# A change to a kernel

A Trainium2 kernel in Tile. Each change is traced through the code before it is run; then its result is given, and at the end why.

## The inputs

From the reference program:

~~~python
D_MODEL = 2048
BATCH = 1
SEQ = 256
DEPTH = 1
HEAD_DIM = 128
ATTN_WIDTH = D_MODEL // 2
ATTN_HEADS = ATTN_WIDTH // HEAD_DIM
CONV_WIDTH = D_MODEL - ATTN_WIDTH
CONV_GROUPS = CONV_WIDTH // HEAD_DIM
MIX_WIDTH = ATTN_WIDTH + CONV_WIDTH
IN_WIDTH = 3 * ATTN_WIDTH + 2 * CONV_WIDTH
DILATED_PATTERNS = ((128, 1), (512, 4), (2048, 16))
CONV_KERNEL = 31
D_FF = 5632
ROPE_THETA = 10000.0
NORM_EPS = 1e-6
N_MOD = 9
MASK_VALUE = -1e30
kernel_name = "hybrid_dilated_attn_conformer_conv_macaron"
_first_inputs = setup_inputs
_narrow_inputs = setup_inputs
~~~

The reference program's inputs, by name, type and shape:

~~~text
x: float32 [1, 256, 2048]
c: float32 [1, 2048]
w_ada: float32 [1, 2048, 18432]
b_ada: float32 [1, 18432]
ffn1_pre_g: float32 [1, 2048]
ffn1_w_gate: float32 [1, 2048, 5632]
ffn1_w_up: float32 [1, 2048, 5632]
ffn1_w_down: float32 [1, 5632, 2048]
ffn1_post_g: float32 [1, 2048]
mix_pre_g: float32 [1, 2048]
w_in: float32 [1, 2048, 5120]
conv_w: float32 [1, 31, 1024]
conv_b: float32 [1, 1024]
conv_ln_g: float32 [1, 1024]
conv_ln_b: float32 [1, 1024]
attn_out_g: float32 [1, 1024]
conv_out_g: float32 [1, 1024]
w_out: float32 [1, 2048, 2048]
mix_post_g: float32 [1, 2048]
ffn2_pre_g: float32 [1, 2048]
ffn2_w_gate: float32 [1, 2048, 5632]
ffn2_w_up: float32 [1, 2048, 5632]
ffn2_w_down: float32 [1, 5632, 2048]
ffn2_post_g: float32 [1, 2048]
~~~

## The kernel

This version passes the check below.

~~~python
from contextlib import ExitStack
import numpy as np
import concourse.bass as bass
import concourse.tile as tile
from concourse import mybir
from concourse._compat import with_exitstack
F32 = mybir.dt.float32
F32R = mybir.dt.float32r
AF = mybir.ActivationFunctionType
ALU = mybir.AluOpType
AX = mybir.AxisListType
PSUM = bass.MemoryType.PSUM
P = 128
D = 2048
S = 256
NT = S // P
F = 5632
NK = D // P
BLK = 512
HD = 128
HEADS = 8
HB = 4
AW = 1024
CW = 1024
NCT = CW // P
TAPS = 31
PAD = TAPS // 2
EPS = 1e-6
CH = 2
MW = 1024
HEAD = 4
TAIL = 4
JF = 4
CRATE = 1.8
LRATE = 0.72
MRATE = 0.8
RD = 2
AD = 2
UD = 1
RAW = 7
HILO = 4
SLOT = 4 * (S + 2 * PAD)
STAGES1 = ((0, 4), (4, 8), (8, 12), (12, 16))
STAGES2 = ((0, 4), (4, 10), (10, 16))
@with_exitstack
def encoder_layer(ctx, tc, a, consts, out):
    nc = tc.nc
    keep = ctx.enter_context(tc.tile_pool(name="keep", bufs=1))
    wpool = ctx.enter_context(tc.tile_pool(name="wpool", bufs=HILO))
    mpool = ctx.enter_context(tc.tile_pool(name="mpool", bufs=2))
    work = ctx.enter_context(tc.tile_pool(name="work", bufs=1))
    psum = ctx.enter_context(tc.tile_pool(name="psum", bufs=3 * NT, space=PSUM))
    tpsum = ctx.enter_context(tc.tile_pool(name="tpsum", bufs=2, space=PSUM))
    def f32(t):
        return t.bitcast(F32)
    def tr_ps(name):
        return tpsum.tile([P, 512], F32, tag="tr", name=name)
    def mm_ps(name):
        return [psum.tile([P, BLK], F32, tag="mm", name=f"{name}_t{t}") for t in range(NT)]
    def small(name, n, dt=F32):
        return work.tile([P, n], dt, tag="small", bufs=12, name=name)
    def junk(name):
        return work.tile([P, BLK], F32, tag="junk", name=name)
    lanes = []
    def lane(gen, rate):
        entry = [gen, rate, 0.0]
        lanes.append(entry)
        return entry
    def step(entry):
        try:
            next(entry[0])
        except StopIteration:
            lanes.remove(entry)
    later = []
    def defer(chunks, fn):
        later.append([chunks, fn])
    def tick():
        for entry in list(later):
            entry[0] -= 1
            if entry[0] <= 0:
                later.remove(entry)
                entry[1]()
        for entry in list(lanes):
            entry[2] += entry[1]
            while entry[2] >= 1.0 and entry in lanes:
                entry[2] -= 1.0
                step(entry)
    def drain(entry):
        while entry in lanes:
            step(entry)
    def drain_all():
        for entry in list(lanes):
            drain(entry)
    ident = keep.tile([P, P], F32, name="ident")
    crow = work.tile([NK, P], F32, tag="rows", name="crow")
    nc.scalar.dma_start(crow, a["c"].rearrange("o (j p) -> (o j) p", p=P))
    nc.scalar.dma_start(ident, consts["ident"])
    ones = keep.tile([P, P], F32, name="ones")
    nc.vector.memset(ones, 1.0)
    mhalf = keep.tile([P, 1], F32, name="mhalf")
    nc.vector.memset(mhalf, -0.5)
    cact = keep.tile([P, NK], F32, name="cact")
    ps = tr_ps("ps_c")
    nc.tensor.transpose(ps[:, :NK], crow, ident[:NK, :NK])
    nc.scalar.activation(cact, ps[:, :NK], AF.Silu)
    pcols = {}
    def load_cols(names, i):
        rows = work.tile([P, P], F32, tag="rows", name=f"rows{i}")
        at = 0
        for name in names:
            n = a[name].shape[1] // P
            nc.gpsimd.dma_start(rows[at:at + n, :], a[name].rearrange("o (j p) -> (o j) p", p=P))
            pcols[name] = (at, n, i)
            at += n
        prm = keep.tile([P, sum(a[n].shape[1] for n in names) // P], F32, name=f"prm{i}")
        ps = tr_ps(f"ps_prm{i}")
        nc.tensor.transpose(ps[:, :at], rows[:at, :], ident[:at, :at])
        nc.scalar.copy(prm[:, :at], ps[:, :at])
        pcols[i] = prm
    def pcol(name, j=None):
        o, n, i = pcols[name]
        prm = pcols[i]
        return prm[:, o:o + n] if j is None else prm[:, o + j:o + j + 1]
    x = keep.tile([P, NT, D], F32, name="x")
    w_ada = a["w_ada"]
    b_ada = a["b_ada"]
    def mod_sum(vs, c0, n):
        both = mpool.tile([P, MW], F32, tag="acc", name=f"acc{vs[0]}_{c0}")
        nc.gpsimd.memset(both, 0.0)
        accs = []
        for m, v in enumerate(vs):
            n0 = v * D + c0
            acc = both[:, m * n:(m + 1) * n]
            nc.gpsimd.dma_start(acc[0:1, :], b_ada[0:1, n0:n0 + n])
            accs.append(acc)
        kt = CH * BLK // n
        for j0 in range(0, NK, kt):
            ws = []
            for v in vs:
                n0 = v * D + c0
                raw = wpool.tile([P, CH, BLK], F32, tag="raw", bufs=RAW, name=f"ada{v}_{c0}_{j0}")
                w = raw.rearrange("p a b -> p (a b)").rearrange("p (j n) -> p j n", n=n)
                nc.sync.dma_start(w, w_ada[j0 * P:(j0 + kt) * P, n0:n0 + n].rearrange(
                    "(j p) n -> p j n", p=P))
                ws.append(w)
            for j in range(kt):
                for w, acc in zip(ws, accs):
                    nc.vector.scalar_tensor_tensor(acc, w[:, j, :], cact[:, j0 + j:j0 + j + 1], acc,
                                                   op0=ALU.mult, op1=ALU.add)
            for v in vs:
                yield
        return accs
    def mod_cols(vs, dsts, c0, n):
        accs = yield from mod_sum(vs, c0, n)
        for v, dst, acc in zip(vs, dsts, accs):
            for m in range(0, n, BLK):
                nj = min(BLK, n - m) // P
                ps = tr_ps(f"psc{v}_{c0 + m}")
                for j in range(nj):
                    nc.tensor.transpose(ps[:, j * P:(j + 1) * P], acc[:, m + j * P:m + (j + 1) * P],
                                        ident)
                jk = junk(f"jc{v}_{c0 + m}")
                for j in range(nj):
                    d = (c0 + m) // P + j
                    nc.scalar.activation(jk[:, :P], ps[:, j * P:(j + 1) * P], AF.Copy,
                                         accum_out=dst[:, d:d + 1])
    def affine_tiles(i):
        return (keep.tile([P, NK], F32, name=f"A{i}"), keep.tile([P, NK], F32, name=f"B{i}"))
    def mod_affine(vsh, vsc, gname, A, B, c0, n):
        if 2 * n <= MW:
            yield from mod_cols((vsc, vsh), (A, B), c0, n)
        else:
            yield from mod_cols((vsc,), (A,), c0, n)
            yield from mod_cols((vsh,), (B,), c0, n)
        j0, j1 = c0 // P, (c0 + n) // P
        nc.vector.scalar_tensor_tensor(A[:, j0:j1], A[:, j0:j1], 1.0, pcol(gname)[:, j0:j1],
                                       op0=ALU.add, op1=ALU.mult)
    def mod_gate(v, gname, factor, gc):
        for c0 in range(0, D, MW):
            yield from mod_cols((v,), (gc,), c0, MW)
        nc.vector.scalar_tensor_tensor(gc, gc, factor, pcol(gname), op0=ALU.mult, op1=ALU.mult)
    def gate_tile(gc, i):
        G = [slot(f"a{p}4", [P, NT, BLK], f"G{i}{p}") for p in "hl"]
        for n in range(0, D, BLK):
            ps = tr_ps(f"psg{i}_{n}")
            for j in range(BLK // P):
                g = gc[:, n // P + j:n // P + j + 1]
                nc.tensor.matmul(ps[:, j * P:(j + 1) * P], g.to_broadcast([P, P]), ident,
                                 start=True, stop=True)
            nc.scalar.copy(G[n // MW][:, n % MW // BLK, :], ps)
        return G
    def slot(tag, shape, name, dt=F32):
        n = int(np.prod(shape[1:]))
        t = work.tile([P, SLOT if tag in ("ah5", "al5") else 4 * S], dt, tag=tag, name=name)[:, :n]
        if len(shape) == 3:
            t = t.rearrange("p (a b) -> p a b", b=shape[2])
        elif len(shape) == 4:
            t = t.rearrange("p (a b c) -> p a b c", b=shape[2], c=shape[3])
        return t
    class Parts:
        def __init__(self, base, tag, slots):
            self.base, self.tag, self.hi, self.lo = base, tag, [], []
            for i in slots:
                self.add(i)
        def add(self, i):
            self.put(len(self.hi), f"{self.tag}h{i}", f"{self.tag}l{i}")
        def put(self, n, hi, lo):
            for parts, tag, p in ((self.hi, hi, "h"), (self.lo, lo, "l")):
                parts.extend([None] * (n + 1 - len(parts)))
                parts[n] = slot(tag, [P, 4, S], f"{self.base}{p}{n}", F32R)
        def h(self, k, n=1):
            return self.hi[k // 4][:, k % 4:k % 4 + n, :]
        def l(self, k, n=1):
            return self.lo[k // 4][:, k % 4:k % 4 + n, :]
    def wchunk(w, r0, kt, cols, name):
        raw = wpool.tile([P, CH, BLK], F32, tag="raw", bufs=RAW, name=f"raw_{name}")
        hi = wpool.tile([P, CH, BLK], F32R, tag="hi", name=f"hi_{name}")
        lo = wpool.tile([P, CH, BLK], F32R, tag="lo", name=f"lo_{name}")
        r, h, l = raw[:, :kt, :], hi[:, :kt, :], lo[:, :kt, :]
        n = BLK // len(cols)
        for m, n0 in enumerate(cols):
            nc.sync.dma_start(r[:, :, m * n:(m + 1) * n],
                              w[r0:r0 + kt * P, n0:n0 + n].rearrange("(j p) n -> p j n", p=P))
        nc.scalar.copy(h, r)
        nc.vector.tensor_tensor(l, r, f32(h), op=ALU.subtract)
        return h, l
    class Group:
        def __init__(self, ps, xT, w, k0, nk, n0, name, first=True, last=True, kx=0):
            self.ps, self.xT, self.w, self.k0, self.nk, self.name = ps, xT, w, k0, nk, name
            self.cols = n0 if isinstance(n0, tuple) else (n0,)
            self.first, self.last, self.kx = first, last, kx
            self.chunks = -(-nk // CH)
        def load(self, c):
            kt = min(CH, self.nk - c * CH)
            return wchunk(self.w, (self.k0 + c * CH) * P, kt, self.cols, f"{self.name}_{c}")
        def products(self, c, t, hl):
            ts = slice(t * P, (t + 1) * P)
            o = self.ps[t]
            for j in range(min(CH, self.nk - c * CH)):
                k = c * CH + j
                xh = self.xT.h(self.kx + k)[:, 0, ts]
                xl = self.xT.l(self.kx + k)[:, 0, ts]
                h, l = hl[0][:, j, :], hl[1][:, j, :]
                nc.tensor.matmul(o, xh, h, start=self.first and k == 0, stop=False)
                nc.tensor.matmul(o, xh, l, start=False, stop=False)
                nc.tensor.matmul(o, xl, h, start=False, stop=self.last and k == self.nk - 1)
    def in_step(work):
        hls = [g.load(c) for g, c in work]
        for t in range(NT):
            for (g, c), hl in zip(work, hls):
                g.products(c, t, hl)
        for _ in work:
            tick()
    def group(*args, head=0, tail=0, **kw):
        g = Group(*args, **kw)
        head = min(head, g.chunks - tail)
        mid = range(head, g.chunks - tail)
        for cs in (range(head), *([c] for c in mid), range(g.chunks - tail, g.chunks)):
            in_step([(g, c) for c in cs])
    def square_sum(src, dst, name):
        nc.scalar.activation(junk(name)[:, :src.shape[-1]], src, AF.Square, accum_out=dst)
    def rstd_parts(ssp, n, name, act=False):
        k = ssp.shape[-1]
        ms, r = small(f"s_{name}", 1), small(name, 1)
        if act:
            nc.scalar.activation(junk(f"j_{name}")[:, :k], ssp, AF.Copy, scale=1.0 / n, bias=EPS / k,
                                 accum_out=ms)
        else:
            nc.vector.tensor_reduce(ms, ssp, axis=AX.X, op=ALU.add)
            nc.vector.tensor_scalar(ms, ms, 1.0 / n, EPS, op0=ALU.mult, op1=ALU.add)
        nc.gpsimd.tensor_tensor(r, ms, mhalf, op=ALU.pow)
        return r
    def diag_of(r, name, act=False):
        d = work.tile([P, P], F32, tag="diag", bufs=2, name=name)
        if act:
            nc.scalar.activation(d, ident, AF.Copy, scale=r)
        else:
            nc.vector.tensor_scalar(d, ident, r, None, op0=ALU.mult)
        return d
    def split_to(dst, k, n, src, ts=slice(0, S)):
        hi, lo = dst.h(k, n)[:, :, ts], dst.l(k, n)[:, :, ts]
        nc.scalar.copy(hi, src)
        nc.vector.tensor_tensor(lo, src, f32(hi), op=ALU.subtract)
    def pre_norm(hT, dg, A, B, j0, j1, i, t0=0, t1=NT):
        n = (t1 - t0) * P
        for j in range(j0, j1, 2):
            ps = tr_ps(f"pst{i}_{j}_{t0}")
            hf = work.tile([P, 2, S], F32, tag="hf", bufs=2, name=f"hf{i}_{j}_{t0}")
            h = hf[:, :, :n]
            for jj in range(2):
                o = ps[:, jj * S:jj * S + n]
                for t in range(t0, t1):
                    nc.tensor.matmul(o[:, (t - t0) * P:(t - t0 + 1) * P],
                                     x[:, t, (j + jj) * P:(j + jj + 1) * P], dg[t],
                                     start=True, stop=True)
                nc.scalar.activation(h[:, jj, :], o, AF.Identity,
                                     bias=B[:, j + jj:j + jj + 1], scale=A[:, j + jj:j + jj + 1])
            split_to(hT, j, 2, h, slice(t0 * P, t1 * P))
    def transposed(src, ps, n=2):
        for jj in range(n):
            for t in range(NT):
                nc.tensor.transpose(ps[:, jj * S + t * P:jj * S + (t + 1) * P],
                                    src[:, t, jj * P:(jj + 1) * P], ident)
        return ps.rearrange("p (j s) -> p j s", s=S)
    def post_block(f, ssp, G, t, db):
        square_sum(f[db][:, t, :], ssp[:, t * 4 + db:t * 4 + db + 1], "jp")
        nc.vector.tensor_tensor(f[db][:, t, :], f[db][:, t, :], G[db // 2][:, db % 2, :],
                                op=ALU.mult)
    def f_tiles(i, tags=("fs0", "fs1", "fs2", "fs3")):
        return [slot(tag, [P, NT, BLK], f"f{i}_{db}") for db, tag in enumerate(tags)]
    def post_rstd(ssp, i, t):
        return rstd_parts(ssp[:, t * 4:(t + 1) * 4], D, f"pr{i}_{t}")
    def post_add(f, r, i, t):
        sx = small(f"sx{i}_{t}", 4)
        for db in range(4):
            xs = x[:, t, db * BLK:(db + 1) * BLK]
            nc.vector.scalar_tensor_tensor(xs, f[db][:, t, :], r, xs, op0=ALU.mult, op1=ALU.add)
            square_sum(xs, sx[:, db:db + 1], "jx")
        return diag_of(rstd_parts(sx, D, f"r{i}_{t}"), f"dg{i}_{t}")
    def next_norm(f, ssp, A, B, j1, i):
        hT = Parts(f"h{i}", "h", range(4))
        jh = min(HEAD * CH, j1)
        dg = [post_add(f, post_rstd(ssp, i, 0), i, 0)]
        pre_norm(hT, dg, A, B, 0, JF, i, 0, 1)
        dg.append(post_add(f, post_rstd(ssp, i, 1), i, 1))
        pre_norm(hT, dg, A, B, JF, jh, i, 0, 1)
        pre_norm(hT, dg, A, B, 0, jh, i, 1, 2)
        pre_norm(hT, dg, A, B, jh, j1, i)
        return hT, dg
    def act_out(aT, i, gs, pu, name):
        k0 = 4 * len(aT.hi)
        ac = work.tile([P, NT, BLK], F32, tag="ac", name=f"ac{name}")
        for t in range(NT):
            nc.vector.tensor_tensor(ac[:, t, :], pu[t], gs[:, t, :], op=ALU.mult)
        def turn(q):
            src = transposed(ac[:, :, q * 256:(q + 1) * 256], tr_ps(f"pa{name}_{q}"))
            split_to(aT, k0 + 2 * q, 2, src)
        aT.add(i)
        defer(AD, lambda: turn(0))
        defer(AD + 1, lambda: turn(1))
    def gs_tile(name):
        return work.tile([P, NT, BLK], F32, tag="gs", name=f"gs{name}")
    def ffn_up(aT, slot_i, hT, wg, wu, b, i):
        pg = mm_ps(f"pg{i}_{b}")
        group(pg, hT, wg, 0, NK, b * BLK, f"g{i}_{b}")
        gs = gs_tile(f"{i}_{b}")
        for t in range(NT):
            nc.scalar.activation(gs[:, t, :], pg[t], AF.Silu)
        pu = mm_ps(f"pu{i}_{b}")
        group(pu, hT, wu, 0, NK, b * BLK, f"u{i}_{b}")
        act_out(aT, slot_i, gs, pu, f"{i}_{b}")
    def ffn_down(f, aT, wd, ba, bb, th, G, ssp, i):
        for db in range(4):
            pd = mm_ps(f"pd{i}_{th}_{db}")
            group(pd, aT, wd, ba * 4, (bb - ba) * 4, db * BLK, f"d{i}_{th}_{db}",
                  tail=TAIL if th == 1 and db == 3 else 0)
            for t in range(NT):
                if th == 0:
                    nc.scalar.copy(f[db][:, t, :], pd[t])
                else:
                    nc.vector.tensor_tensor(f[db][:, t, :], pd[t], f[db][:, t, :], op=ALU.add)
                if th == 1:
                    post_block(f, ssp, G, t, db)
    ROUNDS = ((0, 6, (0, 1, 2, 3, 4, 5)), (6, 11, (0, 1, 2, 3, 5)))
    def ffn_start(hT, wg, wu, i, stages, mods_of, norm_of, last_lane, begin=None):
        nb = ROUNDS[0][1]
        aT = Parts(f"a{i}_0", "a", ())
        sums = {}
        for b in range(nb):
            for n, w in enumerate("gu"):
                sums[w, b] = slot(f"a{'hl'[n]}{b}" if b < 4 else f"fs{2 * (b - 4) + n}",
                                  [P, NT, BLK], f"sum{w}{i}_{b}")
        def open_group(w, b, s, ka, kb, ps, first=True, last=True):
            wt = wg if w == "g" else wu
            return Group(ps, hT, wt, ka, kb - ka, b * BLK, f"{w}{i}_{b}_{s}_{ka}", kx=ka,
                         first=first, last=last)
        def run(g):
            for c in range(g.chunks):
                in_step([(g, c)])
        order = [(w, b) for b in range(nb) for w in "gu"]
        for s, (k0, k1) in enumerate(stages):
            begun, ahead = {}, 0
            if s == 0 and begin:
                begun, ahead = begin(open_group, run, order)
            nxt = None
            if s + 1 < len(stages):
                nxt = lane(mods_of(s + 1), 4 * (stages[s + 1][1] - k1) / (nb * (k1 - k0) - 2 - ahead))
            else:
                lane(*last_lane)
            for w, b in order:
                if nxt is not None and (w, b) == order[-1]:
                    drain(nxt)
                    norm_of(s + 1)
                ps, ka = begun.get((w, b), (None, k0))
                if ps is None:
                    ps = mm_ps(f"p{w}{i}_{b}_{s}")
                if ka < k1:
                    run(open_group(w, b, s, ka, k1, ps, first=ka == k0))
                dst = sums[w, b]
                for t in range(NT):
                    if s == 0:
                        nc.scalar.copy(dst[:, t, :], ps[t])
                    else:
                        nc.vector.tensor_tensor(dst[:, t, :], ps[t], dst[:, t, :], op=ALU.add)
                if s + 1 == len(stages):
                    if w == "g":
                        gs = gs_tile(f"{i}_{b}")
                        for t in range(NT):
                            nc.scalar.activation(gs[:, t, :], dst[:, t, :], AF.Silu)
                    else:
                        act_out(aT, ROUNDS[0][2][b], gs, [dst[:, t, :] for t in range(NT)], f"{i}_{b}")
        return aT
    def ffn_rest(hT, aT, wg, wu, wd, gate, i):
        for th, (ba, bb, slots) in enumerate(ROUNDS):
            if th > 0:
                aT = Parts(f"a{i}_{th}", "a", ())
                for b in range(ba, bb):
                    ffn_up(aT, slots[b - ba], hT, wg, wu, b, i)
            else:
                f = f_tiles(i)
                ssp = small(f"ssp{i}", 8)
            G = gate() if th == 1 else None
            ffn_down(f, aT, wd, ba, bb, th, G, ssp, i)
        return f, ssp
    A1, B1 = affine_tiles(1)
    A2, B2 = affine_tiles(2)
    A3, B3 = affine_tiles(3)
    def stage_mods(vsh, vsc, gname, A, B, k0, k1):
        while k0 < k1:
            n = min(BLK // P, k1 - k0)
            yield from mod_affine(vsh, vsc, gname, A, B, k0 * P, n * P)
            k0 += n
    def ffn1_mods(s):
        return stage_mods(0, 1, "ffn1_pre_g", A1, B1, *STAGES1[s])
    def ffn2_mods(s):
        return stage_mods(6, 7, "ffn2_pre_g", A3, B3, *STAGES2[s])
    sx = [small(f"sx0_{t}", 4) for t in range(NT)]
    first = ffn1_mods(0)
    for n in range(4 * STAGES1[0][1]):
        next(first)
        if n % 2 == 1 and n < 8:
            db = n // 2
            for t in range(NT):
                xs = x[:, t, db * BLK:(db + 1) * BLK]
                nc.sync.dma_start(xs, a["x"][t * P:(t + 1) * P, db * BLK:(db + 1) * BLK])
                square_sum(xs, sx[t][:, db:db + 1], "jx")
        if n == 0:
            load_cols(("ffn1_pre_g", "mix_pre_g", "ffn2_pre_g", "ffn1_post_g", "mix_post_g",
                       "ffn2_post_g"), 0)
    dg = [diag_of(rstd_parts(sx[t], D, f"r0_{t}", act=True), f"dg0_{t}", act=True) for t in range(NT)]
    for _ in first:
        pass
    hT = Parts("h1", "h", range(4))
    pre_norm(hT, dg, A1, B1, *STAGES1[0], "1_0")
    def begin2(open_group, run, order):
        gs, k1 = {}, STAGES2[0][1]
        for w, b in order[:2]:
            ps = mm_ps(f"p{w}2_{b}_0")
            gs[w, b] = open_group(w, b, 0, 0, k1, ps)
        in_step([(g, c) for g in gs.values() for c in range(g.chunks)])
        return {k: (g.ps, k1) for k, g in gs.items()}, k1
    load_cols(("conv_b", "conv_ln_g", "conv_ln_b", "attn_out_g", "conv_out_g"), 1)
    g1, g2, g3 = [keep.tile([P, NK], F32, name=f"gc{i}") for i in (1, 2, 3)]
    def later_mods():
        yield from mod_gate(2, "ffn1_post_g", 0.5, g1)
        for c0 in range(0, D, MW):
            yield from mod_affine(3, 4, "mix_pre_g", A2, B2, c0, MW)
        yield from mod_gate(5, "mix_post_g", 1.0, g2)
    aT = ffn_start(hT, a["ffn1_w_gate"], a["ffn1_w_up"], 1, STAGES1, ffn1_mods,
                   lambda s: pre_norm(hT, dg, A1, B1, *STAGES1[s], f"1_{s}"),
                   (later_mods(), LRATE))
    f, ssp = ffn_rest(hT, aT, a["ffn1_w_gate"], a["ffn1_w_up"], a["ffn1_w_down"],
                      lambda: gate_tile(g1, 1), 1)
    drain_all()
    hT, dg = next_norm(f, ssp, A2, B2, NK, 2)
    w_in = a["w_in"]
    cos = work.tile([P, NT, HD // 2], F32, name="cos")
    sin = work.tile([P, NT, 2, HD // 2], F32, name="sin")
    lnc = work.tile([P, NT, S], F32, name="lnc")
    nc.sync.dma_start(cos, consts["cos"].rearrange("(t p) h -> p t h", p=P))
    nc.sync.dma_start(sin, consts["sin"].rearrange("(t p) (r h) -> p t r h", p=P, r=2))
    nc.sync.dma_start(lnc, consts["lnc"].rearrange("(t p) k -> p t k", p=P))
    cw = work.tile([P, NCT, TAPS], F32, name="cw")
    cwr = work.tile([TAPS, CW], F32, tag="gs", name="cwr")
    nc.sync.dma_start(cwr, a["conv_w"])
    for ct in range(NCT):
        ps = tr_ps(f"pcw{ct}")
        nc.tensor.transpose(ps[:, :TAPS], cwr[:, ct * P:(ct + 1) * P], ident[:TAPS, :TAPS])
        nc.scalar.copy(cw[:, ct, :], ps[:, :TAPS])
    UW = S + 2 * PAD
    uT = [slot(f"a{p}5", [P, 4, UW], f"uT{p}") for p in "hl"]
    co = [slot(f"ah{i}", [P, 4, S], f"co{i}") for i in range(2)]
    attn = [slot(f"ah{2 + i}", [P, NT, BLK], f"attn{i}") for i in range(2)]
    for u in uT:
        nc.gpsimd.memset(u[:, :, :PAD], 0.0)
        nc.gpsimd.memset(u[:, :, PAD + S:], 0.0)
    def in_group(o, name, head=0):
        ps = mm_ps(f"p{name}")
        group(ps, hT, w_in, 0, NK, o, name, head=head)
        return ps
    def conv():
        for ct in range(0, NCT, 2):
            for k in range(TAPS):
                for c in (ct, ct + 1):
                    d = co[c // 4][:, c % 4, :]
                    src = uT[c // 4][:, c % 4, k:k + S]
                    w = cw[:, c, k:k + 1]
                    if k == 0:
                        nc.vector.tensor_scalar(d, src, w, pcol("conv_b", c), op0=ALU.mult,
                                                op1=ALU.add)
                    else:
                        nc.vector.scalar_tensor_tensor(d, src, w, d, op0=ALU.mult, op1=ALU.add)
                yield
    def rope_T(pt, name, tag):
        src = [p.rearrange("p (h r e) -> p h r e", h=HB, r=2) for p in pt]
        ra = gs_tile(f"ra_{name}")
        rb = work.tile([P, NT, BLK], F32, tag="ac", name=f"rb_{name}")
        rav = ra.rearrange("p t (h r e) -> p t h r e", h=HB, r=2)
        rbv = rb.rearrange("p t (h r e) -> p t h r e", h=HB, r=2)
        c = [cos[:, t, None, None, :].to_broadcast([P, HB, 2, HD // 2]) for t in range(NT)]
        for t in range(NT):
            nc.vector.tensor_tensor(rav[:, t], src[t], c[t], op=ALU.mult)
            for r in range(2):
                sg = sin[:, t, r, None, :].to_broadcast([P, HB, HD // 2])
                nc.vector.tensor_tensor(rbv[:, t, :, r, :], src[t][:, :, 1 - r, :], sg, op=ALU.mult)
            nc.gpsimd.tensor_tensor(ra[:, t, :], ra[:, t, :], rb[:, t, :], op=ALU.add)
        T = slot(tag, [P, HB, S], f"T{name}")
        def turn(q):
            pst = transposed(ra[:, :, q * 256:(q + 1) * 256], tr_ps(f"prt_{name}_{q}"))
            nc.scalar.copy(T[:, 2 * q:2 * q + 2, :], pst)
        defer(RD, lambda: turn(0))
        defer(RD + 1, lambda: turn(1))
        return T
    scale = HD ** -0.5
    v_of = {}
    sa = small("sa", 4)
    def attention(hb, qT, kT):
        eTs = [slot(f"al{2 + i}", [P, 2, NT, S], f"eT{hb}_{i}") for i in range(2)]
        sms, zs = {}, {}
        def scores(h):
            pss = tr_ps(f"pss{hb}_{h}")
            for t in range(NT):
                nc.tensor.matmul(pss[:, t * S:(t + 1) * S], qT[:, h, t * P:(t + 1) * P], kT[:, h, :],
                                 start=True, stop=True)
            sm = work.tile([P, NT, S], F32, tag="hf", bufs=2, name=f"sm{hb}_{h}")
            nc.vector.scalar_tensor_tensor(sm, pss.rearrange("p (t k) -> p t k", k=S), scale, lnc,
                                           op0=ALU.mult, op1=ALU.add)
            nmx = small(f"nmx{hb}_{h}", NT)
            nc.vector.tensor_reduce(nmx, sm, axis=AX.X, op=ALU.max, negate=True)
            z = work.tile([P, NT], F32, tag="z", bufs=5, name=f"z{hb}_{h}")
            for t in range(NT):
                nc.scalar.activation(sm[:, t, :], sm[:, t, :], AF.Exp, bias=nmx[:, t:t + 1], scale=1.0,
                                     accum_out=z[:, t:t + 1])
            nc.vector.reciprocal(z, z)
            sms[h], zs[h] = sm, z
        def turn(h):
            pse = tr_ps(f"pse{hb}_{h}")
            for kt in range(NT):
                for t in range(NT):
                    nc.tensor.transpose(pse[:, kt * S + t * P:kt * S + (t + 1) * P],
                                        sms[h][:, t, kt * P:(kt + 1) * P], ident)
            nc.scalar.copy(eTs[h // 2][:, h % 2], pse.rearrange("p (k s) -> p k s", s=S))
        def output(h):
            eT, v = eTs[h // 2][:, h % 2], v_of[hb]
            pso = tr_ps(f"pso{hb}_{h}")
            for t in range(NT):
                for kt in range(NT):
                    nc.tensor.matmul(pso[:, t * HD:(t + 1) * HD], eT[:, kt, t * P:(t + 1) * P],
                                     v[:, kt, h * HD:(h + 1) * HD], start=(kt == 0), stop=(kt == NT - 1))
            for t in range(NT):
                nc.scalar.activation(attn[hb][:, t, h * HD:(h + 1) * HD], pso[:, t * HD:(t + 1) * HD],
                                     AF.Copy, scale=zs[h][:, t:t + 1])
        for _ in range(RD + 1):
            yield
        for n in range(HB + 1):
            if n < HB:
                scores(n)
                yield
            if n > 0:
                turn(n - 1)
                yield
        while hb not in v_of:
            yield
        for h in range(HB):
            output(h)
            yield
        for t in range(NT):
            square_sum(attn[hb][:, t, :], sa[:, t * 2 + hb:t * 2 + hb + 1], "ja")
    mT = Parts("m", "h", ())
    def attn_parts(hb, hi, lo):
        mT.put(hb, hi, lo)
        for q in range(2):
            k = hb * 4 + 2 * q
            src = transposed(attn[hb][:, :, q * 256:(q + 1) * 256], tr_ps(f"pma{k}"))
            h = work.tile([P, 2, S], F32, tag="hf", bufs=2, name=f"hfm_{k}")
            for jj in range(2):
                nc.scalar.activation(h[:, jj, :], src[:, jj, :], AF.Copy,
                                     scale=pcol("attn_out_g", k + jj))
            split_to(mT, k, 2, h)
            yield
    def heads(hb):
        qT = rope_T(in_group(hb * BLK, f"q{hb}"), f"q{hb}", f"fs{2 * hb}")
        kT = rope_T(in_group(AW + hb * BLK, f"k{hb}"), f"k{hb}", f"fs{2 * hb + 1}")
        def chain():
            yield from attention(hb, qT, kT)
            yield
            yield from attn_parts(hb, *(("fs0", "fs1") if hb == 0 else ("hh1", "hl1")))
        att = chain()
        if hb == 1:
            att = lane(att, 1.0)
        pv = in_group(2 * AW + hb * BLK, f"v{hb}")
        v = slot(f"al{hb}", [P, NT, BLK], f"v{hb}")
        for t in range(NT):
            nc.scalar.copy(v[:, t, :], pv[t])
        v_of[hb] = v
        return att
    def chan_sum(src, name):
        ps = tr_ps(name)
        for ct in range(NCT):
            nc.tensor.matmul(ps[:, :S], ones, src(ct), start=(ct == 0), stop=(ct == NCT - 1))
        return ps[:, :S]
    def co_at(ct):
        return co[ct // 4][:, ct % 4, :]
    def rstd_cols(ps, n, name):
        rep = work.tile([P, S], F32, tag="ln", name=f"rep{name}")
        nc.scalar.activation(rep, ps, AF.Copy, scale=1.0 / n, bias=EPS)
        yield
        pt = tr_ps(f"pt{name}")
        for t in range(NT):
            nc.tensor.transpose(pt[:, t * P:(t + 1) * P], rep[:, t * P:(t + 1) * P], ident)
        r = small(f"rc{name}", NT)
        nc.vector.tensor_copy(r, pt.rearrange("p (t s) -> p t s", s=P)[:, :NT, 0])
        nc.gpsimd.tensor_tensor(r, r, mhalf.to_broadcast([P, NT]), op=ALU.pow)
        return r
    def layer_norm():
        sqt = [slot(f"a{p}5", [P, 4, S], f"sq{p}") for p in "hl"]
        def sq(ct):
            return sqt[ct // 4][:, ct % 4, :]
        mu = work.tile([P, S], F32, tag="ln", name="mu")
        nc.scalar.activation(mu, chan_sum(co_at, "psmu"), AF.Copy, scale=1.0 / CW)
        yield
        for ct in range(NCT):
            nc.vector.tensor_tensor(co_at(ct), co_at(ct), mu, op=ALU.subtract)
            nc.scalar.activation(sq(ct), co_at(ct), AF.Square)
            if ct % 4 == 3:
                yield
        yield
        rl = yield from rstd_cols(chan_sum(sq, "psvar"), CW, "l")
        yield
        ps = tr_ps("psrl")
        for t in range(NT):
            nc.tensor.matmul(ps[:, t * P:(t + 1) * P], rl[:, t:t + 1].to_broadcast([P, P]), ident,
                             start=True, stop=True)
        rlr = work.tile([P, S], F32, tag="ln", name="rlr")
        nc.scalar.copy(rlr, ps[:, :S])
        yield
        for ct in range(NCT):
            c = co_at(ct)
            nc.vector.tensor_tensor(c, c, rlr, op=ALU.mult)
            nc.scalar.activation(c, c, AF.Silu, bias=pcol("conv_ln_b", ct),
                                 scale=pcol("conv_ln_g", ct))
            if ct % 2 == 1:
                yield
        for ct in range(0, NCT, 2):
            if ct % 4 == 0:
                mT.put(2 + ct // 4, f"hh{2 + ct // 4}", f"hl{2 + ct // 4}")
            h = work.tile([P, 2, S], F32, tag="hf", bufs=2, name=f"hfc_{ct}")
            for jj in range(2):
                nc.scalar.activation(sq(ct + jj), co_at(ct + jj), AF.Square)
                nc.vector.tensor_scalar(h[:, jj, :], co_at(ct + jj), pcol("conv_out_g", ct + jj), None,
                                        op0=ALU.mult)
            split_to(mT, 8 + ct, 2, h)
            yield
        rc["conv"] = yield from rstd_cols(chan_sum(sq, "pscr"), CW, "c")
    def conv_chain():
        yield from conv()
        conv_entry[1] = 1.0
        while 1 not in v_of:
            yield
        yield from layer_norm()
    rc = {}
    QC = BLK // 2
    conv_entry = None
    for g in range(CW // QC):
        ps = in_group((3 * AW + g * QC, 3 * AW + CW + g * QC), f"c{g}", head=HEAD if g == 0 else 0)
        gs = gs_tile(f"c{g}")
        ac = work.tile([P, NT, BLK], F32, tag="ac", name=f"cac{g}")
        for t in range(NT):
            nc.scalar.activation(gs[:, t, :QC], ps[t][:, QC:], AF.Sigmoid)
            nc.vector.tensor_tensor(ac[:, t, :QC], ps[t][:, :QC], gs[:, t, :QC], op=ALU.mult)
        def turn(g=g, ac=ac):
            nonlocal conv_entry
            src = transposed(ac[:, :, :QC], tr_ps(f"pcu{g}"))
            c = 2 * (g % 2)
            nc.scalar.copy(uT[g // 2][:, c:c + 2, PAD:PAD + S], src)
            if g == 0:
                conv_entry = lane(conv_chain(), CRATE)
        defer(UD, turn)
    G2 = gate_tile(g2, 2)
    att0 = lane(heads(0), 1.0)
    att1 = heads(1)
    drain(att0)
    att1[1] = 1.4
    mods = lane(ffn2_mods(0), MRATE)
    f = f_tiles("m", ("fs2", "fs3", "al0", "al1"))
    ssp = small("sspm", 8)
    w_out = a["w_out"]
    pos = [mm_ps(f"po{db}") for db in range(3)]
    for db in range(3):
        group(pos[db], mT, w_out, 0, 4, db * BLK, f"oa{db}", last=False)
    drain(att1)
    ra = [rstd_parts(sa[:, t * 2:t * 2 + 2], AW, f"ra{t}") for t in range(NT)]
    for db in range(4):
        if db < 3:
            po = pos[db]
            group(po, mT, w_out, 4, 4, db * BLK, f"ob{db}", first=False, kx=4)
        else:
            po = mm_ps("po3")
            group(po, mT, w_out, 0, 8, db * BLK, "oa3")
        for t in range(NT):
            nc.scalar.activation(f[db][:, t, :], po[t], AF.Copy, scale=ra[t])
    drain(conv_entry)
    drain(mods)
    r2 = rc["conv"]
    for db in range(4):
        po = mm_ps(f"pc{db}")
        group(po, mT, w_out, 8, 8, db * BLK, f"oc{db}", kx=8, tail=TAIL if db == 3 else 0)
        for t in range(NT):
            nc.vector.scalar_tensor_tensor(f[db][:, t, :], po[t], r2[:, t:t + 1],
                                           f[db][:, t, :], op0=ALU.mult, op1=ALU.add)
            post_block(f, ssp, G2, t, db)
    hT, dg = next_norm(f, ssp, A3, B3, STAGES2[0][1], 3)
    aT = ffn_start(hT, a["ffn2_w_gate"], a["ffn2_w_up"], 2, STAGES2, ffn2_mods,
                   lambda s: pre_norm(hT, dg, A3, B3, *STAGES2[s], f"3_{s}"),
                   (mod_gate(8, "ffn2_post_g", 0.5, g3), 0.3), begin2)
    f, ssp = ffn_rest(hT, aT, a["ffn2_w_gate"], a["ffn2_w_up"], a["ffn2_w_down"],
                      lambda: gate_tile(g3, 3), 2)
    for t in range(NT):
        r = post_rstd(ssp, 4, t)
        for db in range(4):
            s = slice(db * BLK, (db + 1) * BLK)
            o = f[db][:, t, :]
            nc.vector.scalar_tensor_tensor(o, o, r, x[:, t, s], op0=ALU.mult, op1=ALU.add)
            nc.sync.dma_start(out[t * P:(t + 1) * P, s], o)
def _constants():
    half = HD // 2
    inv = np.float32(10000.0) ** (-np.arange(half, dtype=np.float32) / np.float32(half))
    ang = np.arange(S, dtype=np.float32)[:, None] * inv.astype(np.float32)[None, :]
    ang = ang.astype(np.float64)
    i = np.arange(S)[:, None]
    j = np.arange(S)[None, :]
    count = np.zeros((S, S), np.int64)
    for window, dilation in ((128, 1), (512, 4), (2048, 16)):
        n = window // (2 * dilation)
        count += ((i - j) % dilation == 0) & (np.abs(i - j) // dilation <= n)
    lnc = np.where(count > 0, np.log(np.maximum(count, 1)), -1e30)
    return {
        "ident": np.eye(P, dtype=np.float32),
        "cos": np.cos(ang).astype(np.float32),
        "sin": np.concatenate([-np.sin(ang), np.sin(ang)], axis=1).astype(np.float32),
        "lnc": lnc.astype(np.float32),
    }
_LAYERED = ("w_ada", "ffn1_w_gate", "ffn1_w_up", "ffn1_w_down", "w_in", "conv_w", "w_out",
            "ffn2_w_gate", "ffn2_w_up", "ffn2_w_down", "x")
_INS = ("x", "c", "w_ada", "b_ada", "ffn1_pre_g", "ffn1_w_gate", "ffn1_w_up", "ffn1_w_down",
        "ffn1_post_g", "mix_pre_g", "w_in", "conv_w", "conv_b", "conv_ln_g", "conv_ln_b",
        "attn_out_g", "conv_out_g", "w_out", "mix_post_g", "ffn2_pre_g", "ffn2_w_gate",
        "ffn2_w_up", "ffn2_w_down", "ffn2_post_g")
def kernel(**inputs):
    import concourse.bacc as _bacc
    from concourse.bass_utils import run_bass_kernel_spmd as _run
    nc = _bacc.Bacc("TRN2", target_bir_lowering=False, num_devices=1)
    arrays, a, consts = {}, {}, {}
    for name in _INS:
        v = np.ascontiguousarray(inputs[name])
        if name in _LAYERED:
            v = v.reshape(v.shape[1:])
        arrays[f"in_{name}"] = v
        a[name] = nc.dram_tensor(f"in_{name}", v.shape, mybir.dt.from_np(v.dtype),
                                 kind="ExternalInput").ap()
    for name, v in _constants().items():
        arrays[f"const_{name}"] = v
        consts[name] = nc.dram_tensor(f"const_{name}", v.shape, mybir.dt.from_np(v.dtype),
                                      kind="ExternalInput").ap()
    out = nc.dram_tensor("out", (S, D), F32, kind="ExternalOutput").ap()
    with tile.TileContext(nc) as tc:
        encoder_layer(tc, a, consts, out)
    r = _run(nc, [arrays], core_ids=[0])
    return r.results[0]["out"].reshape(1, S, D)
~~~

## The check

Each version is built for the chip and then run in the instruction-level simulator with its race detector on. The run must end, and the outputs must be finite and agree with the reference within bounds. A version can fail by a data race, a semaphore race, a deadlock, NaN or inf, wrong values, a read of memory that it has not written, or a refusal by the build. The simulator fills memory that was never written with NaN and refuses most reads of bytes that still belong to an earlier tile. Tile gives a tile its slot at its first write; tiles of one tag take their slots in the order in which the code first writes them, while other ready work may be reordered; a deadlock over slots is found when the kernel is built.

## Change 1, to the kernel above

~~~diff
--- before.py
+++ after.py
@@ -222,17 +222,22 @@
             nc.sync.dma_start(r[:, :, m * n:(m + 1) * n],
                               w[r0:r0 + kt * P, n0:n0 + n].rearrange("(j p) n -> p j n", p=P))
         nc.scalar.copy(h, r)
-        nc.vector.tensor_tensor(l, r, f32(h), op=ALU.subtract)
-        return h, l
+        def rest():
+            nc.vector.tensor_tensor(l, r, f32(h), op=ALU.subtract)
+        return (h, l), rest
     class Group:
         def __init__(self, ps, xT, w, k0, nk, n0, name, first=True, last=True, kx=0):
             self.ps, self.xT, self.w, self.k0, self.nk, self.name = ps, xT, w, k0, nk, name
             self.cols = n0 if isinstance(n0, tuple) else (n0,)
             self.first, self.last, self.kx = first, last, kx
             self.chunks = -(-nk // CH)
-        def load(self, c):
+        def begin_load(self, c):
             kt = min(CH, self.nk - c * CH)
             return wchunk(self.w, (self.k0 + c * CH) * P, kt, self.cols, f"{self.name}_{c}")
+        def load(self, c):
+            hl, rest = self.begin_load(c)
+            rest()
+            return hl
         def products(self, c, t, hl):
             ts = slice(t * P, (t + 1) * P)
             o = self.ps[t]
@@ -244,19 +249,33 @@
                 nc.tensor.matmul(o, xh, h, start=self.first and k == 0, stop=False)
                 nc.tensor.matmul(o, xh, l, start=False, stop=False)
                 nc.tensor.matmul(o, xl, h, start=False, stop=self.last and k == self.nk - 1)
-    def in_step(work):
-        hls = [g.load(c) for g, c in work]
+    def in_step(work, hls=None):
+        hls = hls or [g.load(c) for g, c in work]
         for t in range(NT):
             for (g, c), hl in zip(work, hls):
                 g.products(c, t, hl)
         for _ in work:
             tick()
-    def group(*args, head=0, tail=0, **kw):
-        g = Group(*args, **kw)
+    def run_group(g, head=0, tail=0, hls=None):
         head = min(head, g.chunks - tail)
         mid = range(head, g.chunks - tail)
         for cs in (range(head), *([c] for c in mid), range(g.chunks - tail, g.chunks)):
-            in_step([(g, c) for c in cs])
+            in_step([(g, c) for c in cs], hls)
+            hls = None
+    def group(*args, head=0, tail=0, **kw):
+        run_group(Group(*args, **kw), head, tail)
+    class Ahead:
+        def __init__(self, work):
+            self.work, self.hls, self.rests = work, [], []
+        def cast(self):
+            if len(self.hls) < len(self.work):
+                g, c = self.work[len(self.hls)]
+                hl, rest = g.begin_load(c)
+                self.hls.append(hl)
+                self.rests.append(rest)
+        def rest(self):
+            if self.rests:
+                self.rests.pop(0)()
     def square_sum(src, dst, name):
         nc.scalar.activation(junk(name)[:, :src.shape[-1]], src, AF.Square, accum_out=dst)
     def rstd_parts(ssp, n, name, act=False):
@@ -310,23 +329,38 @@
         return [slot(tag, [P, NT, BLK], f"f{i}_{db}") for db, tag in enumerate(tags)]
     def post_rstd(ssp, i, t):
         return rstd_parts(ssp[:, t * 4:(t + 1) * 4], D, f"pr{i}_{t}")
-    def post_add(f, r, i, t):
-        sx = small(f"sx{i}_{t}", 4)
+    def post_add(f, r, i, t, sx):
         for db in range(4):
             xs = x[:, t, db * BLK:(db + 1) * BLK]
             nc.vector.scalar_tensor_tensor(xs, f[db][:, t, :], r, xs, op0=ALU.mult, op1=ALU.add)
             square_sum(xs, sx[:, db:db + 1], "jx")
-        return diag_of(rstd_parts(sx, D, f"r{i}_{t}"), f"dg{i}_{t}")
-    def next_norm(f, ssp, A, B, j1, i):
-        hT = Parts(f"h{i}", "h", range(4))
+    IN_ORDER = {mybir.EngineType.DVE, mybir.EngineType.Activation}
+    def next_norm(hT, f, ssp, A, B, j1, i, evict, ahead):
         jh = min(HEAD * CH, j1)
-        dg = [post_add(f, post_rstd(ssp, i, 0), i, 0)]
-        pre_norm(hT, dg, A, B, 0, JF, i, 0, 1)
-        dg.append(post_add(f, post_rstd(ssp, i, 1), i, 1))
-        pre_norm(hT, dg, A, B, JF, jh, i, 0, 1)
-        pre_norm(hT, dg, A, B, 0, jh, i, 1, 2)
-        pre_norm(hT, dg, A, B, jh, j1, i)
-        return hT, dg
+        sx = [small(f"sx{i}_{t}", 4) for t in range(NT)]
+        with tc.manual_schedule(engines=IN_ORDER):
+            evict(0)
+            r = post_rstd(ssp, i, 0)
+            ahead.cast()
+            ahead.rest()
+            ahead.cast()
+            post_add(f, r, i, 0, sx[0])
+            evict(1)
+            dg = [diag_of(rstd_parts(sx[0], D, f"r{i}_0"), f"dg{i}_0")]
+            ahead.rest()
+            ahead.cast()
+            pre_norm(hT, dg, A, B, 0, 2, i, 0, 1)
+            r = post_rstd(ssp, i, 1)
+            pre_norm(hT, dg, A, B, 2, JF, i, 0, 1)
+            ahead.rest()
+            ahead.cast()
+            post_add(f, r, i, 1, sx[1])
+            pre_norm(hT, dg, A, B, JF, min(JF + 2, jh), i, 0, 1)
+            ahead.rest()
+            dg.append(diag_of(rstd_parts(sx[1], D, f"r{i}_1"), f"dg{i}_1"))
+            pre_norm(hT, dg, A, B, JF + 2, jh, i, 0, 1)
+            pre_norm(hT, dg, A, B, 0, jh, i, 1, 2)
+        return dg
     def act_out(aT, i, gs, pu, name):
         k0 = 4 * len(aT.hi)
         ac = work.tile([P, NT, BLK], F32, tag="ac", name=f"ac{name}")
@@ -354,13 +388,16 @@
             pd = mm_ps(f"pd{i}_{th}_{db}")
             group(pd, aT, wd, ba * 4, (bb - ba) * 4, db * BLK, f"d{i}_{th}_{db}",
                   tail=TAIL if th == 1 and db == 3 else 0)
-            for t in range(NT):
+            def evict(t, db=db, pd=pd):
                 if th == 0:
                     nc.scalar.copy(f[db][:, t, :], pd[t])
                 else:
                     nc.vector.tensor_tensor(f[db][:, t, :], pd[t], f[db][:, t, :], op=ALU.add)
-                if th == 1:
                     post_block(f, ssp, G, t, db)
+            if th == 1 and db == 3:
+                return evict
+            for t in range(NT):
+                evict(t)
     ROUNDS = ((0, 6, (0, 1, 2, 3, 4, 5)), (6, 11, (0, 1, 2, 3, 5)))
     def ffn_start(hT, wg, wu, i, stages, mods_of, norm_of, last_lane, begin=None):
         nb = ROUNDS[0][1]
@@ -420,8 +457,8 @@
                 f = f_tiles(i)
                 ssp = small(f"ssp{i}", 8)
             G = gate() if th == 1 else None
-            ffn_down(f, aT, wd, ba, bb, th, G, ssp, i)
-        return f, ssp
+            evict = ffn_down(f, aT, wd, ba, bb, th, G, ssp, i)
+        return f, ssp, evict
     A1, B1 = affine_tiles(1)
     A2, B2 = affine_tiles(2)
     A3, B3 = affine_tiles(3)
@@ -453,12 +490,9 @@
     hT = Parts("h1", "h", range(4))
     pre_norm(hT, dg, A1, B1, *STAGES1[0], "1_0")
     def begin2(open_group, run, order):
-        gs, k1 = {}, STAGES2[0][1]
-        for w, b in order[:2]:
-            ps = mm_ps(f"p{w}2_{b}_0")
-            gs[w, b] = open_group(w, b, 0, 0, k1, ps)
-        in_step([(g, c) for g in gs.values() for c in range(g.chunks)])
-        return {k: (g.ps, k1) for k, g in gs.items()}, k1
+        in_step(ahead.work, ahead.hls)
+        k1 = STAGES2[0][1]
+        return {k: (g.ps, k1) for k, g in zip(order2, heads2)}, k1
     load_cols(("conv_b", "conv_ln_g", "conv_ln_b", "attn_out_g", "conv_out_g"), 1)
     g1, g2, g3 = [keep.tile([P, NK], F32, name=f"gc{i}") for i in (1, 2, 3)]
     def later_mods():
@@ -469,10 +503,17 @@
     aT = ffn_start(hT, a["ffn1_w_gate"], a["ffn1_w_up"], 1, STAGES1, ffn1_mods,
                    lambda s: pre_norm(hT, dg, A1, B1, *STAGES1[s], f"1_{s}"),
                    (later_mods(), LRATE))
-    f, ssp = ffn_rest(hT, aT, a["ffn1_w_gate"], a["ffn1_w_up"], a["ffn1_w_down"],
-                      lambda: gate_tile(g1, 1), 1)
+    f, ssp, evict = ffn_rest(hT, aT, a["ffn1_w_gate"], a["ffn1_w_up"], a["ffn1_w_down"],
+                             lambda: gate_tile(g1, 1), 1)
     drain_all()
-    hT, dg = next_norm(f, ssp, A2, B2, NK, 2)
+    hT = Parts("h2", "h", range(4))
+    QC = BLK // 2
+    ps_c0 = mm_ps("pc0")
+    first = Group(ps_c0, hT, a["w_in"], 0, NK, (3 * AW, 3 * AW + CW), "c0")
+    ahead = Ahead([(first, c) for c in range(HEAD)])
+    dg = next_norm(hT, f, ssp, A2, B2, NK, 2, evict, ahead)
+    in_step(ahead.work, ahead.hls)
+    pre_norm(hT, dg, A2, B2, HEAD * CH, NK, 2)
     w_in = a["w_in"]
     cos = work.tile([P, NT, HD // 2], F32, name="cos")
     sin = work.tile([P, NT, 2, HD // 2], F32, name="sin")
@@ -494,9 +535,9 @@
     for u in uT:
         nc.gpsimd.memset(u[:, :, :PAD], 0.0)
         nc.gpsimd.memset(u[:, :, PAD + S:], 0.0)
-    def in_group(o, name, head=0):
+    def in_group(o, name):
         ps = mm_ps(f"p{name}")
-        group(ps, hT, w_in, 0, NK, o, name, head=head)
+        group(ps, hT, w_in, 0, NK, o, name)
         return ps
     def conv():
         for ct in range(0, NCT, 2):
@@ -679,10 +720,14 @@
             yield
         yield from layer_norm()
     rc = {}
-    QC = BLK // 2
     conv_entry = None
     for g in range(CW // QC):
-        ps = in_group((3 * AW + g * QC, 3 * AW + CW + g * QC), f"c{g}", head=HEAD if g == 0 else 0)
+        if g == 0:
+            ps = ps_c0
+            for c in range(HEAD, first.chunks):
+                in_step([(first, c)])
+        else:
+            ps = in_group((3 * AW + g * QC, 3 * AW + CW + g * QC), f"c{g}")
         gs = gs_tile(f"c{g}")
         ac = work.tile([P, NT, BLK], F32, tag="ac", name=f"cac{g}")
         for t in range(NT):
@@ -725,17 +770,29 @@
     for db in range(4):
         po = mm_ps(f"pc{db}")
         group(po, mT, w_out, 8, 8, db * BLK, f"oc{db}", kx=8, tail=TAIL if db == 3 else 0)
-        for t in range(NT):
+        def evict(t, db=db, po=po):
             nc.vector.scalar_tensor_tensor(f[db][:, t, :], po[t], r2[:, t:t + 1],
                                            f[db][:, t, :], op0=ALU.mult, op1=ALU.add)
             post_block(f, ssp, G2, t, db)
-    hT, dg = next_norm(f, ssp, A3, B3, STAGES2[0][1], 3)
+        if db < 3:
+            for t in range(NT):
+                evict(t)
+    hT = Parts("h3", "h", range(4))
+    order2 = [("g", 0), ("u", 0)]
+    heads2 = []
+    for w, b in order2:
+        wt = a["ffn2_w_gate" if w == "g" else "ffn2_w_up"]
+        heads2.append(Group(mm_ps(f"p{w}2_{b}_0"), hT, wt, 0, STAGES2[0][1], b * BLK,
+                            f"{w}2_{b}_0_0"))
+    ahead = Ahead([(g, c) for g in heads2 for c in range(g.chunks)])
+    dg = next_norm(hT, f, ssp, A3, B3, STAGES2[0][1], 3, evict, ahead)
     aT = ffn_start(hT, a["ffn2_w_gate"], a["ffn2_w_up"], 2, STAGES2, ffn2_mods,
                    lambda s: pre_norm(hT, dg, A3, B3, *STAGES2[s], f"3_{s}"),
                    (mod_gate(8, "ffn2_post_g", 0.5, g3), 0.3), begin2)
-    f, ssp = ffn_rest(hT, aT, a["ffn2_w_gate"], a["ffn2_w_up"], a["ffn2_w_down"],
-                      lambda: gate_tile(g3, 3), 2)
+    f, ssp, evict = ffn_rest(hT, aT, a["ffn2_w_gate"], a["ffn2_w_up"], a["ffn2_w_down"],
+                             lambda: gate_tile(g3, 3), 2)
     for t in range(NT):
+        evict(t)
         r = post_rstd(ssp, 4, t)
         for db in range(4):
             s = slice(db * BLK, (db + 1) * BLK)
~~~

### Trace

1. The hunks, in order.
 - `wchunk` returns `(h, l), rest`, so the `lo` subtraction is postponed (tags raw, hi, lo).
 - `Group.load` is split into `begin_load` plus `rest()`.
 - `in_step` takes optional `hls`; `group` wraps `run_group`; class `Ahead` is new.
 - `post_add` takes `sx` and no longer builds `diag_of`.
 - `next_norm` takes `hT`, `evict` and `ahead`, and runs under `tc.manual_schedule(engines=IN_ORDER)` (tags small, diag, hf, tr, junk).
 - `ffn_down` returns `evict` for the last block instead of running it; `ffn_rest` hands it on.
 - `begin2` uses prepared groups.
 - The conv group c0 starts early in `ps_c0`; `in_group` loses `head`.
 - The last `oc` block defers its eviction.
 - `heads2` is built before the third norm.
 - The final loop calls `evict(t)` first.

2. Is every `lo` written before a matmul reads it? `load` calls `rest()` at once, so ordinary chunks are as before. For `Ahead`, the calls in `next_norm` run cast, rest, cast, [post_add 0, evict 1, diag], rest, cast, [norm], rest, cast, [post_add 1, norm], rest. That is 4 casts and 4 rests. The work list holds `range(HEAD)` = 4 chunks in the first use, and 2 groups × 4/2 = 2 chunks = 4 in the second. `rests.pop(0)` takes them in order and each rest follows its cast. All four `lo` tiles are written before `in_step(ahead.work, ahead.hls)`. The `rest` closure binds `l, r, h` of its own `wchunk` call, so no late binding mixes chunks.

3. Do the prepared chunks fit their slots? `hi` and `lo` have `bufs=HILO` = 4, and exactly four are held until `in_step`. The preceding group, d1_1_3 or oc3, ran with `tail=TAIL`, so it may hold all four slots itself until its t=1 matmuls end. Cast 1 on ScalarE then waits for those matmuls. Could they wait on something after cast 1? They read `aT` or `mT` and earlier hi/lo tiles and write `pd[1]`, whose PSUM slots come from already evicted groups. Nothing later feeds them. Raw has 7 slots and each is freed by its rest; 4 are enough. No further `wchunk` is called inside `next_norm`, and no `tick` runs there.

4. Does fixing the VectorE and ScalarE order make a cycle? ScalarE: cast 1, cast 2, squares of post_add 0, cast 3, norm activations, cast 4, and so on. VectorE: evict 0, reduce, rest 1, adds of post_add 0, evict 1, ms of r0, diag 0, rest 2. Rest 1 needs cast 1, which is earlier. The squares need the adds, which need `r` from GpSimd, which needs the earlier reduce. The `evict` squares precede the `tensor_reduce` in code. Every data edge points backward in one emission sequence, so only slots could close a loop.
 hf (2): the third `hf` tile waits for the split of the first, whose VectorE subtraction is earlier in code. tr (2): same, by the activations. diag (2): dg0 and dg1 of the previous norm had their last reader in that norm's or its stages' `pre_norm`, all emitted earlier. junk (1): only ScalarE writes it, in code order. No loop appears.

5. The small tag, 12 slots: are more than 12 needed? In `next_norm` first writes run pr0 ms, r; sx0; r0 ms, r; pr1 ms, r; sx1; r1 ms, r = 10. With `ssp` that makes 11, and the third-norm case also has `r2` from `rstd_cols`, whose last reader is `evict(1)`. Even counting all as live together, 12 are enough. The two `sx` tiles are created early but take a slot only at their first square.

6. Are sums complete when read? `post_rstd(ssp, i, 0)` reads `ssp[:, 0:4]`: columns 0–2 come from the db loop and column 3 from `evict(0)`, ahead of it. The t=1 reduce reads columns 4–7 after `evict(1)`. `post_add(f, r, i, 0, sx[0])` reads `f[3][:, 0, :]` after `evict(0)`. `diag_of(rstd_parts(sx[0]...))` follows post_add 0, and likewise for t=1.

7. Does the norm cover every column? Norm 2: j1=16, jh=min(8,16)=8. t=0 covers 0–2, 2–4, 4–6, 6–8; t=1 covers 0–8; then outside, `pre_norm(hT, dg, A2, B2, 8, 16, 2)` does both tokens. `in_step` with chunks 0–3 reads k=0..7 only, all present. Norm 3: j1=4, jh=4; `range(4, 4, 2)` and `range(6, 4, 2)` are empty; t=0 covers 0–4 and t=1 covers 0–4. Chunks 0–1 of each head read k=0..3. `dg[1]` is appended before the t0=1 call.

8. The closures. `evict(t, db=db, pd=pd)` in `ffn_down` reads local `f, ssp, G, th` with th=1, and returns for db==3 at th==1, which is the last round, so `ffn_rest` receives a function. The mix `evict` reads the outer `f, ssp`, which are still the m tiles when `next_norm` runs; they are rebound only after the second `ffn_rest`. `begin2` reads the outer `ahead`, rebound for norm 3 before `ffn_start`; the local `ahead` of `ffn_start` is separate. The `hT` in the lambdas is the h3 object in the second use.

9. PSUM. mm has 6 banks: pd3 holds 2 and `ps_c0` 2; in the third norm pc3 2 and heads 4 = 6. Each tile owns a bank, so `start` at k==0 clears no other group, as the Trainium skill's PSUM page requires of groups sharing a bank. For c0, k=0 starts, chunks `range(4, 8)` continue and k=15 stops. Nothing else writes those banks meanwhile; `pre_norm` and the conv transposes use tr. The heads have k0=0 and nk=4, equal to `open_group(w, b, 0, 0, 4, ps)`, so `ka < k1` is false and no repeat runs.

10. G1 and G2 in ah4/al4 are read by the postponed `post_block`; the next tenants are emitted later (aT part 4 in `ffn_start` 2). In the mix phase fs2/fs3/al0/al1 hold `f` until post_add ends, and the sums that take al0, al1, fs2 and fs3 are written after norm 3. `drain_all()` now sits before the postponed evict, yet its lane touches only A2, B2, gate columns, acc, tr and junk, so no order inverts.

11. Final loop: `evict(0)`, reduce, output, then `evict(1)` writes `f[3][:, 1, :]` while DMAs read `f[db][:, 0, :]`. These are disjoint bytes, and `ssp` columns 4–7 are complete before their reduce.

12. New operands: the casts and subtractions keep their engines and dtypes. The new names `tc.manual_schedule` and `mybir.EngineType` have no lines printed here, so the builder's handling of the region cannot be traced.

13. Weighing: no data, slot or bank fault was found. The riskiest new access is the `lo` read in `in_step(ahead.work, ahead.hls)`, closed by the fourth `ahead.rest()` before `dg.append`. Second is the fixed ScalarE/VectorE order meeting full hi slots, closed by matmuls that depend only on earlier work. The forecast is a pass, with remaining doubt on a slot deadlock at build.

Verdict before the run: it passes the check (chance of passing: 85 in 100).

### Result

The version passed the check. It also gave the right result on a Trainium2 chip.

## Why change 1 passed

A near version read memory that it had not written, or went out of bounds:

~~~text
RuntimeError: Attempt to read data for sbuf tensor B3_91 (id: 17) accessed memory that's uninitialized
~~~

From that version to this one:

~~~diff
--- before.py
+++ after.py
@@ -356,9 +356,8 @@
             ahead.cast()
             post_add(f, r, i, 1, sx[1])
-            pre_norm(hT, dg, A, B, JF, JF + 2, i, 0, 1)
+            pre_norm(hT, dg, A, B, JF, min(JF + 2, jh), i, 0, 1)
             ahead.rest()
             dg.append(diag_of(rstd_parts(sx[1], D, f"r{i}_1"), f"dg{i}_1"))
-            if JF + 2 < jh:
-                pre_norm(hT, dg, A, B, JF + 2, jh, i, 0, 1)
+            pre_norm(hT, dg, A, B, JF + 2, jh, i, 0, 1)
             pre_norm(hT, dg, A, B, 0, jh, i, 1, 2)
         return dg
~~~

The third norm runs before most of its modulation columns exist. `ffn2_mods(0)`, drained earlier, covers `STAGES2[0]` = (0, 4), so `A3` and `B3` hold columns 0 to 3. Columns 4 and up come from `mods_of(s + 1)`, a lane opened inside `ffn_start`, after `next_norm` returns.

`next_norm` is shared. For norm 2, `j1` is 16 and `jh` = min(8, 16) = 8. For norm 3, `j1` is 4 and `jh` = 4. With `JF` = 4, `min(JF + 2, jh)` gives 6 and 4. In norm 3 `range(4, 4, 2)` and the next call's `range(6, 4, 2)` are both empty, so nothing past column 3 is read.

The near version passed `JF + 2` = 6 unclamped. Its `range(4, 6, 2)` ran j = 4 in norm 3, with `bias=B[:, j + jj:j + jj + 1]` on columns 4 and 5 of `B3`. The message names `B3_91` as uninitialized; the column is not named, but columns 4 and 5 are the only ones past column 3 that the near version's `next_norm` reads in norm 3. The deleted `if JF + 2 < jh` guarded a call whose range is empty anyway, so the clamp is the effective line.

The rule, from the checker's description and the message: an activation whose scale or bias reads bytes never written stops the run. The kernel passed in the simulator and on the chip.

The trace in hindsight. Step 7 decided it: it recounted `jh` as 4 and both ranges as empty. It did not say that `B3` beyond column 3 is unwritten then, and step 13 ranked the `lo` read as riskiest instead.

Step 10 is false at least twice. "the next tenants are emitted later (aT part 4 in `ffn_start` 2)" fits G2 only: G1's next tenant in ah4/al4 is G2, from `gate_tile(g2, 2)`. "its lane touches only A2, B2, gate columns, acc, tr and junk" omits tag raw, which `mod_sum` fills.

Step 4 starts ScalarE at "cast 1", but the Square of `evict(0)` comes first, and its list also leaves out the Square of `evict(1)` before cast 3.

Step 12 rested on unprinted builder lines; the result settles that `manual_schedule` builds, and the slot-deadlock doubt.

To carry over. When a helper shared by two calls gets a fixed column range, evaluate it for each call's smallest limit and check that every per-column operand, here scale and bias, is already written for those columns.
